# Initialising the sparse-token sum-of-squares column in the statistics tile for the final norm

A Trainium2 kernel in raw Bass, reviewed for correctness before it was run.

## The reference

~~~python
import jax, jax.numpy as jnp
from jax import lax
import numpy as np
D_MODEL = 2048
BATCH = 1
SEQ = 256
DEPTH = 1
MEM_LEN = 256
EPS = 1e-6
GN_EPS = 1e-5
ROPE_THETA = 10000.0
HEAD_DIM = 64
ATT_Q_HEADS = 16
ATT_KV_HEADS = 2
ATT_WIDTH = ATT_Q_HEADS * HEAD_DIM
WINDOW = 128
BLOCK = 128
RET_HEADS = 4
RET_HEAD_DIM = 256
RET_WIDTH = RET_HEADS * RET_HEAD_DIM
RET_CHUNK = 128
MIX_WIDTH = ATT_WIDTH + RET_WIDTH
ATT_KV_WIDTH = ATT_KV_HEADS * HEAD_DIM
IN_COLS = ATT_WIDTH + 2 * ATT_KV_WIDTH + 4 * RET_WIDTH
XATT_HEADS = 4
XATT_HEAD_DIM = 128
XATT_WIDTH = XATT_HEADS * XATT_HEAD_DIM
PEER_HEADS = 8
PEER_N_KEYS = 128
PEER_N_EXPERTS = PEER_N_KEYS * PEER_N_KEYS
PEER_QUERY_DIM = 256
PEER_HALF_DIM = PEER_QUERY_DIM // 2
PEER_TOPK = 16
PEER_TOKEN_BLOCK = 128
kernel_name = "hymba_swa_retnet_peer_hybrid"
def rmsnorm(x, g):
    xf = x.astype(jnp.float32)
    y = xf * lax.rsqrt(jnp.mean(xf * xf, axis=-1, keepdims=True) + EPS)
    return (y * g.astype(jnp.float32)).astype(x.dtype)
def rope(x, positions):
    dh = x.shape[-1]
    inv_freq = ROPE_THETA ** (-jnp.arange(0, dh, 2, dtype=jnp.float32) / dh)
    ang = positions.astype(jnp.float32)[..., None] * inv_freq
    cos = jnp.cos(ang)[:, :, None, :]
    sin = jnp.sin(ang)[:, :, None, :]
    xf = x.astype(jnp.float32)
    x1, x2 = xf[..., : dh // 2], xf[..., dh // 2:]
    out = jnp.concatenate([x1 * cos - x2 * sin, x2 * cos + x1 * sin], axis=-1)
    return out.astype(x.dtype)
def sliding_window_attention(q, k, v, sinks):
    B, S = q.shape[0], q.shape[1]
    nb = S // BLOCK
    G = ATT_Q_HEADS // ATT_KV_HEADS
    qb = q.reshape(B, nb, BLOCK, ATT_KV_HEADS, G, HEAD_DIM)
    kb = k.reshape(B, nb, BLOCK, ATT_KV_HEADS, HEAD_DIM)
    vb = v.reshape(B, nb, BLOCK, ATT_KV_HEADS, HEAD_DIM)
    pad = ((0, 0), (1, 0), (0, 0), (0, 0), (0, 0))
    kk = jnp.concatenate([jnp.pad(kb, pad)[:, :-1], kb], axis=2)
    vv = jnp.concatenate([jnp.pad(vb, pad)[:, :-1], vb], axis=2)
    scores = jnp.einsum('bnqhgd,bnkhd->bnhgqk', qb, kk).astype(jnp.float32) * (HEAD_DIM ** -0.5)
    qi = jnp.arange(BLOCK)[:, None] + BLOCK
    ki = jnp.arange(2 * BLOCK)[None, :]
    band = (qi - ki >= 0) & (qi - ki < WINDOW)
    blk = jnp.arange(nb)[:, None, None]
    valid = band[None] & ((blk > 0) | (ki[None] >= BLOCK))
    scores = jnp.where(valid[None, :, None, None], scores, -jnp.inf)
    sink = sinks.astype(jnp.float32).reshape(ATT_KV_HEADS, G)[None, None, :, :, None, None]
    sink = jnp.broadcast_to(sink, scores.shape[:-1] + (1,))
    probs = jax.nn.softmax(jnp.concatenate([scores, sink], axis=-1), axis=-1)[..., :-1]
    out = jnp.einsum('bnhgqk,bnkhd->bnqhgd', probs.astype(v.dtype), vv)
    return out.reshape(B, S, ATT_Q_HEADS, HEAD_DIM)
def retention(q, k, v):
    B, S = q.shape[0], q.shape[1]
    C = RET_CHUNK
    nc = S // C
    qc = q.astype(jnp.float32).reshape(B, nc, C, RET_HEADS, RET_HEAD_DIM)
    kc = k.astype(jnp.float32).reshape(B, nc, C, RET_HEADS, RET_HEAD_DIM) * (RET_HEAD_DIM ** -0.5)
    vc = v.astype(jnp.float32).reshape(B, nc, C, RET_HEADS, RET_HEAD_DIM)
    log_gamma = jnp.log1p(-jnp.exp2(-5.0 - jnp.arange(RET_HEADS, dtype=jnp.float32)))
    idx = jnp.arange(C, dtype=jnp.float32)
    diff = idx[:, None] - idx[None, :]
    decay = jnp.where(diff[None] >= 0, jnp.exp(jnp.maximum(diff, 0.0)[None] * log_gamma[:, None, None]), 0.0)
    inner = jnp.einsum('bnihd,bnjhd->bnhij', qc, kc) * decay[None, None]
    inner_out = jnp.einsum('bnhij,bnjhe->bnihe', inner, vc)
    zeta = jnp.exp((C - 1 - idx)[None, :] * log_gamma[:, None])
    xi = jnp.exp((idx + 1)[None, :] * log_gamma[:, None])
    kv = jnp.einsum('bnjhd,hj,bnjhe->bnhde', kc, zeta, vc)
    chunk_decay = jnp.exp(C * log_gamma)[None, :, None, None]
    def step(state, kv_n):
        return state * chunk_decay + kv_n, state
    init = jnp.zeros((B, RET_HEADS, RET_HEAD_DIM, RET_HEAD_DIM), jnp.float32)
    _, states = lax.scan(step, init, jnp.moveaxis(kv, 1, 0))
    states = jnp.moveaxis(states, 0, 1)
    cross = jnp.einsum('bnihd,hi,bnhde->bnihe', qc, xi, states)
    return (inner_out + cross).reshape(B, S, RET_HEADS, RET_HEAD_DIM)
def hybrid_mixer(xn, positions, w_in, sinks, att_gain, ret_gain, w_out):
    B, S, _ = xn.shape
    dt = xn.dtype
    h = xn @ w_in
    splits = [ATT_WIDTH, ATT_WIDTH + ATT_KV_WIDTH, ATT_WIDTH + 2 * ATT_KV_WIDTH]
    base = ATT_WIDTH + 2 * ATT_KV_WIDTH
    splits += [base + RET_WIDTH, base + 2 * RET_WIDTH, base + 3 * RET_WIDTH]
    qa, ka, va, qr, kr, vr, gr = jnp.split(h, splits, axis=-1)
    qa = rope(qa.reshape(B, S, ATT_Q_HEADS, HEAD_DIM), positions)
    ka = rope(ka.reshape(B, S, ATT_KV_HEADS, HEAD_DIM), positions)
    va = va.reshape(B, S, ATT_KV_HEADS, HEAD_DIM)
    oa = sliding_window_attention(qa, ka, va, sinks).astype(jnp.float32)
    oa = oa * lax.rsqrt(jnp.mean(oa * oa, axis=-1, keepdims=True) + EPS)
    oa = oa.reshape(B, S, ATT_WIDTH) * att_gain.astype(jnp.float32)
    qr = rope(qr.reshape(B, S, RET_HEADS, RET_HEAD_DIM), positions)
    kr = rope(kr.reshape(B, S, RET_HEADS, RET_HEAD_DIM), positions)
    vr = vr.reshape(B, S, RET_HEADS, RET_HEAD_DIM)
    orr = retention(qr, kr, vr)
    mu = jnp.mean(orr, axis=-1, keepdims=True)
    var = jnp.mean(jnp.square(orr - mu), axis=-1, keepdims=True)
    orr = ((orr - mu) * lax.rsqrt(var + GN_EPS)).reshape(B, S, RET_WIDTH) * ret_gain.astype(jnp.float32)
    orr = orr * jax.nn.silu(gr.astype(jnp.float32))
    y = jnp.concatenate([oa, orr], axis=-1).astype(dt)
    return y @ w_out
def memory_cross_attention(xn, memn, w_xq, w_xk, w_xv, w_xo):
    B, S, _ = xn.shape
    M = memn.shape[1]
    q = (xn @ w_xq).reshape(B, S, XATT_HEADS, XATT_HEAD_DIM)
    k = (memn @ w_xk).reshape(B, M, XATT_HEADS, XATT_HEAD_DIM)
    v = (memn @ w_xv).reshape(B, M, XATT_HEADS, XATT_HEAD_DIM)
    s = jnp.einsum('bshd,bmhd->bhsm', q, k).astype(jnp.float32) * (XATT_HEAD_DIM ** -0.5)
    p = jax.nn.softmax(s, axis=-1).astype(v.dtype)
    o = jnp.einsum('bhsm,bmhd->bshd', p, v).reshape(B, S, XATT_WIDTH)
    return o @ w_xo
def peer_ffn(xn, w_pq, sub_keys, expert_u, expert_v):
    B, S, D = xn.shape
    T = B * S
    xt = xn.reshape(T, D)
    q = (xt @ w_pq).reshape(T, PEER_HEADS, 2, PEER_HALF_DIM)
    s = jnp.einsum('thpd,hpkd->thpk', q, sub_keys).astype(jnp.float32)
    s1, i1 = lax.top_k(s[:, :, 0], PEER_TOPK)
    s2, i2 = lax.top_k(s[:, :, 1], PEER_TOPK)
    cand_s = (s1[..., :, None] + s2[..., None, :]).reshape(T, PEER_HEADS, PEER_TOPK * PEER_TOPK)
    cand_i = (i1[..., :, None] * PEER_N_KEYS + i2[..., None, :]).reshape(T, PEER_HEADS, PEER_TOPK * PEER_TOPK)
    top_s, top_pos = lax.top_k(cand_s, PEER_TOPK)
    experts = jnp.take_along_axis(cand_i, top_pos, axis=-1)
    gates = jax.nn.softmax(top_s, axis=-1).astype(xn.dtype)
    nblk = T // PEER_TOKEN_BLOCK
    hk = PEER_HEADS * PEER_TOPK
    def block(args):
        xb, eb, gb = args
        u = jnp.take(expert_u, eb, axis=0)
        act = jax.nn.gelu(jnp.einsum('tkd,td->tk', u, xb), approximate=False)
        v = jnp.take(expert_v, eb, axis=0)
        return jnp.einsum('tk,tkd->td', gb * act, v)
    y = lax.map(block, (xt.reshape(nblk, PEER_TOKEN_BLOCK, D),
                        experts.reshape(nblk, PEER_TOKEN_BLOCK, hk),
                        gates.reshape(nblk, PEER_TOKEN_BLOCK, hk)))
    return y.reshape(B, S, D)
def setup_inputs(seed: int = 0) -> dict:
    key = jax.random.key(seed)
    ks = jax.random.split(key, 24)
    nrm = jax.random.normal
    f32 = jnp.float32
    def gain(k, n):
        return 1.0 + 0.02 * nrm(k, (DEPTH, n), f32)
    x = nrm(ks[0], (BATCH, SEQ, D_MODEL), f32)
    mem = nrm(ks[1], (BATCH, MEM_LEN, D_MODEL), f32)
    offsets = jax.random.randint(ks[2], (BATCH, 1), 0, 4096, dtype=jnp.int32)
    positions = offsets + jnp.arange(SEQ, dtype=jnp.int32)[None, :]
    return {
        "x": x,
        "mem": mem,
        "positions": positions,
        "mix_norm_gain": gain(ks[3], D_MODEL),
        "w_in": nrm(ks[4], (DEPTH, D_MODEL, IN_COLS), f32) * D_MODEL ** -0.5,
        "att_sinks": nrm(ks[5], (DEPTH, ATT_Q_HEADS), f32),
        "att_out_gain": gain(ks[6], ATT_WIDTH),
        "ret_out_gain": gain(ks[7], RET_WIDTH),
        "w_out": nrm(ks[8], (DEPTH, MIX_WIDTH, D_MODEL), f32) * MIX_WIDTH ** -0.5,
        "cross_norm_gain": gain(ks[9], D_MODEL),
        "mem_norm_gain": gain(ks[10], D_MODEL),
        "w_xq": nrm(ks[11], (DEPTH, D_MODEL, XATT_WIDTH), f32) * D_MODEL ** -0.5,
        "w_xk": nrm(ks[12], (DEPTH, D_MODEL, XATT_WIDTH), f32) * D_MODEL ** -0.5,
        "w_xv": nrm(ks[13], (DEPTH, D_MODEL, XATT_WIDTH), f32) * D_MODEL ** -0.5,
        "w_xo": nrm(ks[14], (DEPTH, XATT_WIDTH, D_MODEL), f32) * XATT_WIDTH ** -0.5,
        "ffn_norm_gain": gain(ks[15], D_MODEL),
        "w_peer_q": nrm(ks[16], (DEPTH, D_MODEL, PEER_HEADS * PEER_QUERY_DIM), f32) * D_MODEL ** -0.5,
        "peer_sub_keys": nrm(ks[17], (DEPTH, PEER_HEADS, 2, PEER_N_KEYS, PEER_HALF_DIM), f32) * PEER_HALF_DIM ** -0.5,
        "peer_u": nrm(ks[18], (DEPTH, PEER_N_EXPERTS, D_MODEL), f32) * D_MODEL ** -0.5,
        "peer_v": nrm(ks[19], (DEPTH, PEER_N_EXPERTS, D_MODEL), f32) * (PEER_HEADS * PEER_TOPK) ** -0.5,
        "final_norm_gain": 1.0 + 0.02 * nrm(ks[20], (D_MODEL,), f32),
    }
def reference(x, mem, positions, mix_norm_gain, w_in, att_sinks, att_out_gain, ret_out_gain, w_out,
              cross_norm_gain, mem_norm_gain, w_xq, w_xk, w_xv, w_xo, ffn_norm_gain,
              w_peer_q, peer_sub_keys, peer_u, peer_v, final_norm_gain):
    for l in range(DEPTH):
        x = x + hybrid_mixer(rmsnorm(x, mix_norm_gain[l]), positions, w_in[l], att_sinks[l],
                             att_out_gain[l], ret_out_gain[l], w_out[l])
        x = x + memory_cross_attention(rmsnorm(x, cross_norm_gain[l]), rmsnorm(mem, mem_norm_gain[l]),
                                       w_xq[l], w_xk[l], w_xv[l], w_xo[l])
        x = x + peer_ffn(rmsnorm(x, ffn_norm_gain[l]), w_peer_q[l], peer_sub_keys[l], peer_u[l], peer_v[l])
    return rmsnorm(x, final_norm_gain)
_drawn_inputs = setup_inputs
def setup_inputs(seed=0):
    import zlib
    import numpy as np
    out = dict(_drawn_inputs(seed))
    spreads = {}
    factors = {'att_sinks': 8.0,
     'att_out_gain': 4.74,
     'ret_out_gain': 8.0,
     'cross_norm_gain': 8.0,
     'mem_norm_gain': 8.0,
     'ffn_norm_gain': 52.975,
     'final_norm_gain': 8.286}
    for name, (base, spread) in spreads.items():
        noise = np.random.default_rng([zlib.crc32(name.encode()), seed]).standard_normal(out[name].shape)
        drawn = base * np.exp(spread * noise) if base else spread * noise
        out[name] = __import__('jax').numpy.asarray(drawn.astype(out[name].dtype))
    for name, factor in factors.items():
        out[name] = (out[name] * factor).astype(out[name].dtype)
    return out
~~~

## The kernel before

This version read memory that it had not written, or went out of bounds:

~~~text
RuntimeError: Attempt to read data for sbuf tensor stats (id: 14) accessed memory that's partially uninitialized
~~~

Parts that the change does not touch are left out, as marked.

~~~python
from contextlib import ExitStack
import concourse.bass as bass
from concourse import mybir
F32 = mybir.dt.float32
F32R = mybir.dt.float32r
BF16 = mybir.dt.bfloat16
I32 = mybir.dt.int32
U32 = mybir.dt.uint32
ALU = mybir.AluOpType
ACT = mybir.ActivationFunctionType
AX = mybir.AxisListType.X
P = 128
T = 256
TB = T // P
D = 2048
DC = D // P
EPS = 1e-6
GN_EPS = 1e-5
HD, QH, KVH = 64, 16, 2
RH, RD = 4, 256
XH, XD = 4, 128
PH, NK, TOPK = 8, 128, 16
HP = 2 * PH
QA, KA, VA = 0, 1024, 1152
QR, KR, VR, GR = 1280, 2304, 3328, 4352
IN_COLS = 5376
PW = 1024
RAW, FIRST_LOADS = 6, 4
SPL, GPL = 3, 4
BODY = 12
X_CHUNKS = [slice(0, 2), slice(2, 4), slice(4, 8), slice(8, 12), slice(12, 16)]
IN_TILES = [(0, 512), (512, 512), (1024, 256)] + [(QR + 512 * n, 512) for n in range(8)]
W_IN = 0
W_XK = W_IN + DC * IN_COLS // PW
W_OUT = W_XK + 8
W_XQ = W_OUT + 32
W_XV = W_XQ + 8
W_XO = W_XV + 8
W_PQ = W_XO + 8
FRONT = W_PQ + 32
U0 = FRONT
V0 = U0 + 2 * NK
END = V0 + 2 * NK
assert FRONT % BODY == 0
N_IN = 9
N_XK = N_IN + 1
N_OUT = N_XK + 4
N_XQ = N_OUT + 1
N_XV = N_XQ + 1
N_XO = N_XV + 4
N_PQ = N_XO + 4
A_X, A_MEM, A_Y, A_X1, A_MEM2, A_O, A_X2, A_NORMED = 0, 8, 16, 24, 32, 40, 44, 52
T_Y, T_X1, T_X2 = 0, 8, 16
CHUNKS_PER_BODY = BODY // 2
C_TABLES, C_GATE = 48, 54
C_ONES = C_GATE - 2
GROUPS = 3
TS = P // GROUPS
TD = T - TS
PER = -(-P // GROUPS)
TOK_PAIRS = TD // 2
RING = 3
ACT_BANKS = 3
FOLD_BODY = 10
OPENING, SPARE_BLOCKS, VECTOR_LOW = 8, 5, 8
LAST_BODY = 2 * NK // BODY - 1
RESIDUAL = (FOLD_BODY * BODY + 2, LAST_BODY * BODY + 6)
GAINED_AT, ROWS_FROM, WEIGHTS_AT_PIECE, ROWS_UNTIL = 8, 9, 127, 240
ADDED_AT = (*range(244, 242 + 2 * GROUPS, 2), 251)
# ... lines 70 to 75 left out
PAIRS_PER_BODY = 10
assert CHUNKS_PER_BODY % ACT_BANKS == 0 and V0 % 2 == 0 and U0 % BODY == 0
U_BODIES = 2 * NK // BODY
REST = 2 * NK - U_BODIES * BODY
BIG = NK * T
H_AT = 0
XT_AT = 4096
ANG_AT = 8192
Y_AT = TB * IN_COLS
GN_AT = Y_AT + TB * D
QAT_AT = GN_AT + D
KT_AT = QAT_AT + 8 * T
P_AT = KT_AT + 2 * T
PT_AT = P_AT + 1088
KX_AT = P_AT + 2048
VX_AT = KX_AT + 1024
CS_AT = VX_AT + 1024
DEC_AT = CS_AT + 2 * TB * 160
MASK_AT = DEC_AT + 512
ZETA_AT = MASK_AT + 256
INV_AT = ZETA_AT + 8
XI_AT, QXI_AT = VX_AT, VX_AT + 512
QRT_AT = INV_AT + 160
KRT_AT = QRT_AT + RH * 512
IT_AT = KRT_AT + 2 * 512
ST_AT = IT_AT + RH * 256
KZ_AT = ST_AT + 2 * 512
SMALL_AT = KZ_AT + 2 * 256
IDENT_AT = BIG - P
IOTA_AT = IDENT_AT - P
GAIN_AT = IOTA_AT - 6 * DC
ONES_AT = SMALL_AT + 64
DIAG_AT = ONES_AT + P
RB_AT = DIAG_AT + T
BN_AT = RB_AT + T
assert BN_AT + 64 <= GAIN_AT
MEMT_AT = QAT_AT
MEM_AT = QRT_AT
assert MEMT_AT + DC * T <= KX_AT
X1_AT, QXT_AT, TMP_AT = 0, 8192, 4096
ZH_AT = Y_AT + 48
ZL_AT = ZH_AT + DC * T
XR_AT = QRT_AT
PX_AT, PXT_AT = 4096, 6144
HEAD_BANK = (0, 1, 2, 7)
NORM_STEPS = 4
QPT_AT = 19456
C_FREE = QPT_AT // TD
SK_AT = QPT_AT + HP * T
S_AT = SK_AT + HP * P
assert ZL_AT + DC * T <= QPT_AT and ZH_AT >= QXT_AT + XH * T and TMP_AT + DC * T <= ZH_AT
TK_AT = S_AT + TB * HP * P
SEL_AT = NK * TD
PICK_AT = SEL_AT + GROUPS * P
IDX_AT = PICK_AT + 3 * PER + 1
SUMS_AT = IDX_AT + PER
XG_AT = -(-(SUMS_AT + 2 * PER) // 64) * 64
LATE_AT = XG_AT + D
assert SK_AT <= SEL_AT and SUMS_AT + 2 * PER <= TK_AT and LATE_AT + ACT_BANKS * TD <= GAIN_AT
SS, VAR, ROOT, R = 0, 10, 20, 30
N_X, N_MEM, N_X1, N_X2, N_LAST = 0, 2, 4, 6, 8
A_SS, A_VAR, A_ROOT, A_R = 40, 72, 104, 136
R_VAR, R_ROOT, R_R = 168, 176, 184
MX, RV, UNREAD = 192, 216, 9
CM, NM, SM, CR, SC = 40, 48, 56, 64, 72
LAST_SS = 76
SPARSE_R, ONE = 19, 29
TOP = 80
# ... lines 144 to 146 left out
PI = 3.14159250
def hymba_layer(nc, x, mem, x_t, mem_t, pos, gain_cols, gain_rows, w_front, w_u, w_v, sub_keys, sinks,
                ident_d, iota_d, mask_d, decay_d, zeta_d, xi_d, inv_d, u_rows, v_rows, sparse_d, x2_dram, x2t_dram, out, out_rows):
    ctx = ExitStack()
    with ctx:
        def sb(name, shape, dt=F32):
            return ctx.enter_context(nc.sbuf_tensor(name, shape, dt))
        def sem(name):
            return ctx.enter_context(nc.semaphore(name))
        in_big = ExitStack()
        in_big.enter_context(nc.sbuf_tensor("below_z", [P, ZH_AT], F32))
        zh = in_big.enter_context(nc.sbuf_tensor("zh", [P, DC, T], F32R))
        zl = in_big.enter_context(nc.sbuf_tensor("zl", [P, DC, T], F32R))
# ... lines 160 to 167 left out
        i2_table = of_u.enter_context(nc.sbuf_tensor("i2_table", [P, T], F32))
        hot2_rows = of_u.enter_context(nc.sbuf_tensor("hot2_rows", [P, 2, 2, 2, P], F32R))
        of_u.enter_context(nc.sbuf_tensor("hot_skew", [P, 16], F32))
        hot1_row = of_u.enter_context(nc.sbuf_tensor("hot1_row", [P, 2, P], F32R))
# ... lines 172 to 174 left out
        x_parts = first.enter_context(nc.sbuf_tensor("x_parts", [P, 2, DC, T], F32R))
# ... lines 176 to 179 left out
        ps = ctx.enter_context(nc.psum_tensor("ps", [P, 8, 512], F32))
# ... lines 181 to 197 left out
        H = at(H_AT, TB, IN_COLS)
        Y = at(Y_AT, TB, D)
        QAT = at(QAT_AT, 8, T)
        KT = at(KT_AT, KVH, T)
        PR = at(P_AT, 1088)
        PT = at(PT_AT, 8, P)
        KX = at(KX_AT, XH, T)
        VX = at(VX_AT, TB, XH * XD)
        CS = at(CS_AT, 2, TB, 160)
        DEC = at(DEC_AT, RH, P)
        MASK = at(MASK_AT, 2, P)
        ZETA = at(ZETA_AT, RH)
        XI = at(XI_AT, RH, P)
        QXI = at(QXI_AT, 2, 2, P)
        INV = at(INV_AT, 160)
        QRT = at(QRT_AT, RH, 2, T)
        KRT = at(KRT_AT, 2, 2, T)
        IT = at(IT_AT, RH, TB, P)
        ST = at(ST_AT, 2, 2, RD)
        KZ = at(KZ_AT, 2, RD)
        SINK = at(SMALL_AT, QH)
        POSI = at(SMALL_AT + 16, TB).bitcast(I32)
        POSF = at(SMALL_AT + 18, TB)
        NEG_SINK = at(SMALL_AT + 24, QH)
        ANG = at(ANG_AT, 3, TB * 160)
        TURN = at(ANG_AT + 1280, 2, TB * 160).bitcast(I32)
        XT = at(XT_AT, DC, T)
        XT_SQ, X_SUM = at(Y_AT, DC, T), at(QAT_AT, T)
        MEMT = at(MEMT_AT, DC, T)
        GAIN = at(GAIN_AT, 6, DC)
        ONES = at(ONES_AT, P)
        DIAG = at(DIAG_AT, TB, P)
        RB = at(RB_AT, T)
        BN = at(BN_AT, TB * RH, 6)
        MV = at(BN_AT + 48, TB * RH, 2)
        TMP = at(TMP_AT, DC, T)
        X1 = at(X1_AT, TB, D)
        XR = at(XR_AT, TB, D)
        QXT = at(QXT_AT, XH, T)
        WARM = at(QRT_AT, 512)
        PX = at(PX_AT, XH * TB, T)
        PXT = at(PXT_AT, XH, TB, T)
        QPT = at(QPT_AT, HP, T)
        SK = at(SK_AT, HP, NK)
        S = at(S_AT, TB * PH, 2 * NK)
        W = at(0, NK, TD)
        SEL = at(SEL_AT, GROUPS, P)
        PICK = at(PICK_AT, 3 * PER + 1)
        PICK_GATE, PICK_R = at(PICK_AT + 2 * PER, PER), at(PICK_AT + 3 * PER, 1)
        IDX, SUMS, WEIGHTS = (at(IDX_AT + k * PER, PER) for k in range(3))
        X_GAINED = at(XG_AT, D)
        X_S = x2_back[:, 0]
        ROW = [x2_back[:, 1], gather_low[:, 0], gather_low[:, 1]]
        X2_BACK = [x2_back[:, h, 0:8 * TD].rearrange("p (a b) -> p a b", a=8) for h in range(2)]
        FIRST = X2_BACK[0]
        LATE = at(LATE_AT, ACT_BANKS, TD)
        SUM_SQ, ONE_SQ = (at(LATE_AT + k * TD, TD) for k in range(2))
        Y_S, ADDEND = X_GAINED[0:TS], [ROW[1 + k % 2][0:TS] for k in range(GROUPS + 1)]
        SQ, OUT = at(0, DC, TD), at(DC * TD, DC, TD)
        SECOND = at(2 * DC * TD, 8, TD)
        LAST_VAR, LAST_ROOT, LAST_R = (at(10240 + k * TD, TD) for k in range(3))
        LAST_T, LAST_R_PS = ps[:, 1, 0:TD], ps[:, 2, 0:TD]
        LAST_ONES = at(12288, P)
# ... lines 261 to 440 left out
        def _(act):
# ... lines 442 to 585 left out
                act.wait_ge(sums_joined, k0 + (c + 1))
                nc.scalar.activation(ps[:, c % ACT_BANKS, 0:TD], LATE[:, c % ACT_BANKS, :], ACT.Gelu).then_inc(gelu_done, 1)
            for j in range(BODY):
                high(j, 0, U0)
                for what, k in ACT_POINTS.get(U0 + j, ()):
                    do[what](k)
                if j == 4:
                    act.wait_ge(x2_out, 16)
                if j % 2 == 1 and j >= 5:
                    gelu(0, j // 2 - 2)
            def body(i):
                for j in range(BODY):
                    high(j, i, U0)
                    if j % 2 == 1:
                        gelu(i * CHUNKS_PER_BODY - ACT_BANKS, j // 2 - 2 + ACT_BANKS)
            with act.Fori(1, C_TABLES // CHUNKS_PER_BODY - 1) as i:
                body(i)
            act.wait_ge(top_ready, 1)
            act.dma_start(SEL, sparse_d.rearrange("p (a b) -> p a b", a=GROUPS)).then_inc(sparse_in, 16)
            GE = at(TK_AT, TB * PH, TOPK)
            nc.scalar.activation(GE, GE, ACT.Exp).then_inc(top_exp, 1)
            body(C_TABLES // CHUNKS_PER_BODY - 1)
            with act.Fori(C_TABLES // CHUNKS_PER_BODY, C_GATE // CHUNKS_PER_BODY) as i:
                body(i)
            with act.Fori(C_GATE // CHUNKS_PER_BODY, NK // CHUNKS_PER_BODY) as i:
                for j in range(BODY):
                    high(j, i, U0)
                    if j % 2 == 1:
                        gelu_in_place(i * CHUNKS_PER_BODY - ACT_BANKS, j // 2 - 2 + ACT_BANKS)
            for j in range(NK // CHUNKS_PER_BODY * BODY, 2 * NK):
                high(j, 0, U0)
                if j % 2 == 1:
                    gelu_in_place(0, j // 2 - 2)
            def high_v(i, j):
                high(j, i, V0)
            def gated_high(k0, j):
                nc.scalar.activation(gate_parts[:, j % GPL, 0, :], W[:, k0 + j, :], ACT.Copy).then_inc(ghi_done, 1)
            high_v(0, 0)
            gelu_in_place(0, NK - 2)
            act.wait_ge(gated, TOK_PAIRS)
            gated_high(0, 0)
            gated_high(0, 1)
            high_v(0, 1)
            act.wait_ge(used, V0)
            gelu_in_place(0, NK - 1)
            high_v(0, 2)
            gated_high(0, 2)
            gated_high(0, 3)
            def load_addend(k):
                source = x2_dram if k == GROUPS - 1 else X_GAINED[(k + 1) * TS:(k + 2) * TS, :]
                act.dma_start(ADDEND[k], source).then_inc(group_in[k], 16)
            def load_back(h):
                act.dma_start(X2_BACK[h], x2t_dram[:, 8 * h:8 * h + 8, :]).then_inc(x2_in, 16)
            for j in range(3, BODY):
                high_v(0, j)
                if j == 4:
                    act.wait_ge(act_taken, NK)
                if j == 3:
                    for g in range(GROUPS):
                        act.dma_start(X_S[g * TS:(g + 1) * TS, :], x2_dram).then_inc(x_s_in, 16)
                    act.dma_start(X_GAINED, gain_rows[0].partition_broadcast(P)).then_inc(gain_s_in, 16)
                gated_high(0, j + 1)
            with act.Fori(1, FOLD_BODY - 1) as i:
                for j in range(BODY):
                    high_v(i, j)
                    gated_high(i * BODY, j + 1)
            for j in range(BODY):
                high_v(FOLD_BODY - 1, j)
                gated_high((FOLD_BODY - 1) * BODY, j + 1)
                if j == 6:
                    load_back(0)
            for j in range(BODY):
                high_v(FOLD_BODY, j)
                gated_high((FOLD_BODY * BODY + j + 1) % NK - (j + 1), j + 1)
                if j == 5:
                    act.wait_ge(rows_taken, PER)
                    nc.scalar.activation(WEIGHTS, SUMS, ACT.Gelu, scale=PICK_R).then_inc(sparse_gelu, 1)
            with act.Fori(FOLD_BODY + 1, LAST_BODY - 1) as i:
                for j in range(BODY):
                    high_v(i, j)
                    gated_high(i * BODY - NK, j + 1)
            for j in range(BODY):
                high_v(LAST_BODY - 1, j)
                gated_high((LAST_BODY - 1) * BODY - NK, j + 1)
            for j in range(BODY):
                high_v(LAST_BODY, j)
                gated_high(LAST_BODY * BODY - NK, j + 1)
                if j == 0:
                    load_back(1)
                if j == 1:
                    act.wait_ge(rows_taken, 2 * PER)
                    load_addend(0)
                    load_addend(1)
                if j == 6:
                    for k in range(2, GROUPS):
                        act.wait_ge(group_added, k - 1)
                        load_addend(k)
                if j == 8:
                    act.wait_ge(group_added, GROUPS - 1)
                    act.dma_start(ADDEND[GROUPS], gain_rows[1].partition_broadcast(TS)).then_inc(last_gain_s_in, 16)
            for j in range(2 * NK // BODY * BODY, 2 * NK):
                high_v(0, j)
                if j + 1 < 2 * NK:
                    gated_high(-NK, j + 1)
                for c in range((j % 4) * 2, (j % 4) * 2 + 2):
                    act.wait_ge(first_squared, c + 1)
                    nc.scalar.activation(FIRST[:, c, :], FIRST[:, c, :], ACT.Copy, scale=GAIN[:, 5, c:c + 1]).then_inc(first_gained, 1)
            root(10, VAR + N_LAST, ROOT + N_LAST, 1)
            nc.scalar.activation(stats[:, UNREAD:UNREAD + 1], stats[:, VAR + N_LAST:VAR + N_LAST + 1], ACT.Abs_reciprocal_sqrt)
            act.wait_ge(glo_done, NK)
            for c in range(8):
                act.wait_ge(second_joined, c + 1)
                nc.scalar.activation(SQ[:, c, :], SECOND[:, c, :], ACT.Square).then_inc(sq_act, 1)
            act.wait_ge(var_ready, 11)
            nc.scalar.activation(LAST_ROOT, LAST_VAR, ACT.Abs_reciprocal_sqrt).then_inc(root_ready, 1)
            for count, m0, m1 in ((1, 0, 2), (2, 2, SPARE_BLOCKS)):
                act.wait_ge(y_first, count)
                act.dma_start(out[:, m0:m1, :], OUT[:, m0:m1, :]).then_inc(out_done, 16)
        @block.vector
        def _(dve):
            n = [0]
            def step(ins):
                n[0] += 1
                ins.then_inc(dve_step, 1)
                dve.wait_ge(dve_step, n[0])
            def inverse_root(count, var, rt, to, cols, ready=None, scratch=None):
                v, t, r = stats[:, var:var + cols], stats[:, rt:rt + cols], stats[:, to:to + cols]
                dve.wait_ge(root_ready, count)
                if scratch is not None:
                    nc.vector.reciprocal(ps[:, scratch, 0:cols], t)
                step(nc.vector.reciprocal(r, t))
                if scratch is not None:
                    t = ps[:, scratch, 0:cols]
                    step(nc.vector.tensor_tensor(t, t, r, ALU.mult))
                    step(nc.vector.tensor_tensor(t, t, v, ALU.mult))
                    step(nc.vector.tensor_scalar(t, t, -0.5, 1.5, ALU.mult, ALU.add))
                    ins = nc.vector.tensor_tensor(r, t, r, ALU.mult)
                    if ready is None:
                        step(ins)
                    else:
                        ins.then_inc(ready, 1)
                    return
                step(nc.vector.tensor_tensor(t, r, r, ALU.mult))
                step(nc.vector.tensor_tensor(t, t, v, ALU.mult))
                step(nc.vector.tensor_scalar(t, t, -0.5, 1.5, ALU.mult, ALU.add))
                ins = nc.vector.tensor_tensor(r, r, t, ALU.mult)
                if ready is None:
                    step(ins)
                else:
                    ins.then_inc(ready, 1)
            def variances(which):
                if which == N_X:
                    dve.wait_ge(x_sums_out, 1)
                    sums = ps[:, 6, 0:TB]
                else:
                    dve.wait_ge(squares, which)
                    sums = stats[:, SS + which:SS + which + 2]
                nc.vector.tensor_scalar(stats[:, VAR + which:VAR + which + 2], sums, 1.0 / D, EPS, ALU.mult, ALU.add).then_inc(var_ready, 1)
            def inverse_rms(count, which, scratch=None):
                inverse_root(count, VAR + which, ROOT + which, R + which, 2, scratch=scratch)
            def split_low(v, b, count=1):
                dve.wait_ge(xh_ready, v + b + 1)
                hi, lo = (zh, zl) if v == A_X2 else (xh, xl)
                for m in (2 * b, 2 * b + 1):
                    ins = nc.vector.scalar_tensor_tensor(lo[:, m, :], act_source(v, m), GAIN[:, gain_of[v], m:m + 1],
                                                         hi[:, m, :], ALU.mult, ALU.subtract)
                ins.then_inc(xl_ready, count)
            def diagonal(which):
                for tb in range(TB):
                    ins = nc.vector.tensor_scalar(DIAG[:, tb, :], ident, stats[:, R + which + tb:R + which + tb + 1], None, ALU.mult)
                ins.then_inc(diag_ready, 1)
            def inverse_by_token(count, bank):
                dve.wait_ge(rb_ready, count)
                nc.vector.tensor_copy(RB, bank).then_inc(rb_out, 1)
                dve.wait_ge(rb_out, count)
            nc.vector.memset(WARM, 0.0).then_inc(warm_ready, 1)
            dve.wait_ge(gain_in, 16)
            split_low(A_X, 0)
            for part, ready, done in ((slice(0, PW // 2), hi_half, lo_half), (slice(PW // 2, PW), hi_done, lo_done)):
                dve.wait_ge(ready, 1)
                nc.vector.tensor_tensor(wlo[:, 0, part], raw[:, 0, part], whi[:, 0, part], ALU.subtract).then_inc(done, 1)
            for b in range(1, VECTOR_LOW):
                split_low(A_X, b)
                dve.wait_ge(hi_done, b + 1)
                nc.vector.tensor_tensor(wlo[:, b % SPL, :], raw[:, b % RAW, :], whi[:, b % SPL, :], ALU.subtract).then_inc(lo_done, 1)
            nc.vector.memset(stats[:, ONE:ONE + 1], 1.0)
            dve.wait_ge(xt_squared, 4)
            nc.vector.reduce_sum(X_SUM, XT_SQ.rearrange("p m t -> p t m"), AX).then_inc(x_summed, 1)
            dve.wait_ge(angle_in, 2 * 16)
            step(nc.vector.tensor_copy(POSF, POSI))
            for tb in range(TB):
                ins = nc.vector.tensor_scalar(ANG[:, 2, tb * 160:(tb + 1) * 160], INV, POSF[:, tb:tb + 1], None, ALU.mult)
            step(ins)
            turns = ps[:, 4:6, 0:TB * 160]
            for k, shift in ((0, 0.0), (1, 0.25)):
                ins = nc.vector.tensor_scalar(turns[:, k, :], ANG[:, 2, :], 0.15915494309189535, shift, ALU.mult, ALU.add)
            step(ins)
            step(nc.vector.tensor_copy(TURN, turns))
            variances(N_X)
            step(nc.vector.tensor_copy(turns, TURN))
            both = ANG[:, 2, :].unsqueeze(1).broadcast_to([P, 2, TB * 160])
            step(nc.vector.scalar_tensor_tensor(ANG[:, 0:2, :], turns, -C1, both, ALU.mult, ALU.add))
            step(nc.vector.scalar_tensor_tensor(ANG[:, 0:2, :], turns, -C2, ANG[:, 0:2, :], ALU.mult, ALU.add))
            step(nc.vector.scalar_tensor_tensor(turns, turns, -C3, ANG[:, 0:2, :], ALU.mult, ALU.add))
            step(nc.vector.tensor_scalar(turns[:, 1, :], turns[:, 1, :], PI / 2, None, ALU.add))
            nc.vector.tensor_scalar(ANG[:, 0:2, :], turns, PI, -PI, ALU.min, ALU.max).then_inc(angles, 1)
            inverse_rms(1, N_X)
            def memory_inverse(_):
                dve.wait_ge(const_in, 6 * 16)
                step(nc.vector.tensor_copy(iota[:, :], IOTA_F32))
                step(nc.vector.tensor_scalar(NEG_SINK, SINK, -1.0, None, ALU.mult))
                variances(N_MEM)
                inverse_rms(2, N_MEM)
                nc.vector.memset(ONES, 1.0)
                dve.wait_ge(ident_in, 16)
                diagonal(N_MEM)
            def turned(t, heads, half, tab, out):
                x = [ps[:, 2 * (t % 2) + tb, 0:heads * 2 * half].rearrange("p (n two f) -> p n two f", two=2, f=half)
                     for tb in range(TB)]
                crossed = [at(GN_AT + 512 * tb, heads, 2, half) for tb in range(TB)]
                r = [stats[:, R + N_X + tb:R + N_X + tb + 1] for tb in range(TB)]
                sin, cos = ([CS[:, k, tb, tab:tab + half].unsqueeze(1) for tb in range(TB)] for k in range(2))
                for tb in range(TB):
                    for k in range(2):
                        ins = nc.vector.scalar_tensor_tensor(crossed[tb][:, :, k, :], x[tb][:, :, 1 - k, :], r[tb],
                                                             sin[tb].broadcast_to([P, heads, half]), ALU.mult, ALU.mult)
                step(ins)
                for tb in range(TB):
                    for k in range(2):
                        ins = nc.vector.scalar_tensor_tensor(x[tb][:, :, k, :], x[tb][:, :, k, :], r[tb],
                                                             cos[tb].broadcast_to([P, heads, half]), ALU.mult, ALU.mult)
                step(ins)
                for tb in range(TB):
                    for k, op in ((0, ALU.subtract), (1, ALU.add)):
                        ins = out(tb, k, x[tb][:, :, k, :], crossed[tb][:, :, k, :], op)
                return ins
            def in_tile(t):
                c0, w = IN_TILES[t]
                dve.wait_ge(used, TILE_END[t])
                if t == 0:
                    dve.wait_ge(sincos, 1)
                plain = 0 if t < 2 or 3 <= t < 7 else P if t == 2 else w
                for tb in range(TB):
                    if plain:
                        ins = nc.vector.tensor_scalar(H[:, tb, c0 + w - plain:c0 + w], ps[:, 2 * (t % 2) + tb, w - plain:w],
                                                      stats[:, R + N_X + tb:R + N_X + tb + 1], None, ALU.mult)
                if t == 2:
                    def twice(tb, k, x, other, op):
                        to = at(P_AT + tb * KVH * P, KVH, 2, HD)[:, :, :, k * HD // 2:(k + 1) * HD // 2]
                        shape = [P, KVH, 2, HD // 2]
                        return nc.vector.tensor_tensor(to, x.unsqueeze(2).broadcast_to(shape), other.unsqueeze(2).broadcast_to(shape), op)
                    ins = turned(t, KVH, HD // 2, 0, twice)
                elif t < 7:
                    half, tab = (HD // 2, 0) if t < 2 else (RD // 2, 32)
                    def in_place(tb, k, x, other, op):
                        to = H[:, tb, c0:c0 + w].rearrange("p (n two f) -> p n two f", two=2, f=half)
                        return nc.vector.tensor_tensor(to[:, :, k, :], x, other, op)
                    ins = turned(t, w // (2 * half), half, tab, in_place)
                ins.then_inc(tile_out, 1)
                dve.wait_ge(tile_out, 1 + t)
            def qk_copies(g):
                dve.wait_ge(qk_T, g + 1)
                b = 4 if g == 0 else 6
                if g == 0:
                    nc.vector.tensor_copy(KT, ps[:, 6, :].rearrange("p (a b) -> p a b", a=2))
                nc.vector.tensor_copy(QAT[:, 4 * g:4 * g + 4, :],
                                      ps[:, b:b + 2, :].rearrange("p a (b c) -> p (a b) c", b=2)).then_inc(qk_copied, 1)
            def softmax_in(b):
                g, tb, h0, h1, w = BATCH[b]
                m = h1 - h0
                pr = PR[:, 0:m * (w + 1)].rearrange("p (a b) -> p a b", a=m)[:, :, 0:w]
                src = ps[:, 4:6, :].rearrange("p a b -> p (a b)")[:, 0:m * w].rearrange("p (a b) -> p a b", a=m)
                mask = MASK.rearrange("p a b -> p (a b)")[:, 2 * P - w:2 * P].unsqueeze(1).broadcast_to([P, m, w])
                dve.wait_ge(scores, b + 1)
                if b:
                    dve.wait_ge(p_T, b)
                nc.vector.scalar_tensor_tensor(pr, src, HD ** -0.5, mask, ALU.mult, ALU.add).then_inc(scores_read, 1)
                dve.wait_ge(scores_read, b + 1)
                mx = stats[:, MX:MX + m]
                step(nc.vector.reduce_max(mx, pr, AX))
                mx2 = mx.rearrange("p (b a) -> p b a", b=2)
                neg_sink = NEG_SINK[:, h0:h1].rearrange("p (a b) -> p b a", b=2)
                nc.vector.scalar_tensor_tensor(mx2, mx2, -1.0, neg_sink, ALU.mult, ALU.min).then_inc(exp_in, 1)
            def softmax_sum(b):
                g, tb, h0, h1, w = BATCH[b]
                m = h1 - h0
                dve.wait_ge(exp_out, b + 1)
                r = stats[:, RV + 8 * (b % 2):RV + 8 * (b % 2) + m]
                step(nc.vector.reciprocal(r, r))
            def o_rows(b):
                g, tb, h0, h1, w = BATCH[b]
                m = h1 - h0
                dve.wait_ge(o_ready, b + 1)
                r = stats[:, RV + 8 * (b % 2):RV + 8 * (b % 2) + m]
                nc.vector.tensor_tensor(Y[:, tb, h0 * HD:h1 * HD].rearrange("p (a b d) -> p a b d", b=2, d=HD),
                                        ps[:, 6, 0:m * HD].rearrange("p (a b d) -> p a b d", b=2, d=HD),
                                        r.rearrange("p (b a) -> p a b", b=2).unsqueeze(3).broadcast_to([P, m // 2, 2, HD]),
                                        ALU.mult).then_inc(o_out, 1)
            def p_copies(b):
                dve.wait_ge(p_T, b + 1)
                nc.vector.tensor_copy(PT, ps[:, 6:8, :].rearrange("p a (b c) -> p (a b) c", b=4)).then_inc(p_copied, 1)
            def r_copies(r):
                dve.wait_ge(r_T, r + 1)
                if r >= 2:
                    dve.wait_ge(ret_o, r - 1)
                q = ps[:, 4, :].rearrange("p (a b) -> p a b", a=2)
                nc.vector.tensor_copy(QRT[:, r], q)
                nc.vector.tensor_tensor(QXI[:, r % 2], q[:, :, P:T], XI[:, r, :].unsqueeze(1).broadcast_to([P, 2, P]), ALU.mult)
                nc.vector.tensor_copy(KRT[:, r % 2], ps[:, 5, :].rearrange("p (a b) -> p a b", a=2)).then_inc(r_copied, 1)
            def inner_decay(r):
                dve.wait_ge(inner, r + 1)
                nc.vector.tensor_tensor(IT[:, r], ps[:, 6 + r % 2, 0:T].rearrange("p (a b) -> p a b", a=TB),
                                        DEC[:, r, :].unsqueeze(1).broadcast_to([P, TB, P]), ALU.mult).then_inc(inner_out, 1)
            def kz_rows(r):
                if r >= 2:
                    dve.wait_ge(state, r - 1)
                nc.vector.tensor_scalar(KZ[:, r % 2, :], H[:, 0, KR + r * RD:KR + (r + 1) * RD], ZETA[:, r:r + 1],
                                        None, ALU.mult).then_inc(kz_ready, 1)
            def state_copy(r):
                dve.wait_ge(state, r + 1)
                nc.vector.tensor_copy(ST[:, r % 2], ps[:, 5, :].rearrange("p (a b) -> p a b", a=2)).then_inc(state_out, 1)
            SQA = at(GN_AT, 2, 1024)
            def att_variances(_):
                dve.wait_ge(o_out, len(BATCH))
                step(nc.vector.tensor_tensor(SQA, Y[:, :, 0:1024], Y[:, :, 0:1024], ALU.mult))
                ms = stats[:, A_SS:A_SS + 32].rearrange("p (a b) -> p a b", a=TB)
                for tb in range(TB):
                    ins = nc.vector.reduce_sum(ms[:, tb, :], SQA[:, tb, :].rearrange("p (a b) -> p a b", a=QH), AX)
                step(ins)
                nc.vector.tensor_scalar(stats[:, A_VAR:A_VAR + 32], stats[:, A_SS:A_SS + 32], 1.0 / HD, EPS,
                                        ALU.mult, ALU.add).then_inc(var_ready, 1)
            def att_norm(_):
                inverse_root(3, A_VAR, A_ROOT, A_R, 32)
                for tb in range(TB):
                    ya = Y[:, tb, 0:1024].rearrange("p (a b) -> p a b", a=QH)
                    r = stats[:, A_R + 16 * tb:A_R + 16 * tb + 16]
                    ins = nc.vector.tensor_tensor(ya, ya, r.unsqueeze(2).broadcast_to([P, QH, HD]), ALU.mult)
                ins.then_inc(y_ready, 1)
            def ret_moments(r):
                dve.wait_ge(ret_o, r + 1)
                for tb in range(TB):
                    ins = nc.vector.bn_stats(BN[:, r * TB + tb, :], ps[:, 6 + r % 2, tb * RD:(tb + 1) * RD])
                step(ins)
                for tb in range(TB):
                    ins = nc.vector.bn_aggr(MV[:, r * TB + tb, :], BN[:, r * TB + tb, :])
                step(ins)
                nc.vector.tensor_scalar(stats[:, R_VAR + TB * r:R_VAR + TB * r + TB], MV[:, TB * r:TB * r + TB, 1], GN_EPS, None,
                                        ALU.add).then_inc(var_ready, 1)
            def ret_rows(r):
                inverse_root(4 + r, R_VAR + TB * r, R_ROOT + TB * r, R_R + TB * r, TB)
                for tb in range(TB):
                    k = r * TB + tb
                    ins = nc.vector.tensor_scalar(Y[:, tb, 1024 + r * RD:1024 + (r + 1) * RD], ps[:, 6 + r % 2, tb * RD:(tb + 1) * RD],
                                                  MV[:, k, 0:1], stats[:, R_R + k:R_R + k + 1], ALU.subtract, ALU.mult)
                ins.then_inc(ret_o_out, 1)
            def gated_rows(k):
                dve.wait_ge(ret_o_out, 2 * k + 2)
                dve.wait_ge(gate_ready, k + 1)
                for tb in range(TB):
                    y = Y[:, tb, 1024 + 512 * k:1024 + 512 * (k + 1)]
                    ins = nc.vector.tensor_tensor(y, ps[:, 2 * ((9 + k) % 2) + tb, :], y, ALU.mult)
                ins.then_inc(y_ready, 1)
            def memory_keys(_):
                dve.wait_ge(used, W_XK + 8)
                nc.vector.tensor_tensor(KX, ps[:, 2:6, 0:T], RB.unsqueeze(1).broadcast_to([P, XH, T]), ALU.mult).then_inc(tile_out, 1)
            do = {"tile": in_tile, "memory": memory_inverse, "qk": qk_copies, "sin": softmax_in, "ssum": softmax_sum,
                  "o": o_rows, "pt": p_copies, "rc": r_copies, "dec": inner_decay, "kz": kz_rows,
                  "st": state_copy, "att": att_variances, "att_norm": att_norm,
                  "moments": ret_moments, "ret_rows": ret_rows, "gated": gated_rows, "keys": memory_keys,
                  "mem": lambda b: split_low(A_MEM, b), "y": lambda b: split_low(A_Y, b),
                  "rb": lambda _: inverse_by_token(1, ps[:, 7, 0:T])}
# ... lines 957 to 1090 left out
            ROWS = TB * PH
            GE = small(ROWS, TOPK)
            CH = small(2, ROWS * TOPK)
# ... lines 1094 to 1098 left out
            LOW = -3.0e38
# ... lines 1100 to 1293 left out
            for j in range(2, 2 * NK):
# ... lines 1295 to 1322 left out
                if j == 252:
                    dve.wait_ge(group_added, GROUPS)
                    step(nc.vector.tensor_tensor_reduce(ADDEND[GROUPS - 1], Y_S, Y_S, 1.0, 0.0, ALU.mult, ALU.add,
                                                        stats[0:TS, SPARSE_R:SPARSE_R + 1]))
                    nc.vector.tensor_scalar(stats[:, VAR + N_LAST:VAR + N_LAST + 1], stats[:, SPARSE_R:SPARSE_R + 1], 1.0 / D, EPS,
                                            ALU.mult, ALU.add).then_inc(var_ready, 1)
            assert done == 2 * PER
# ... lines 1330 to 1355 left out
        def _(pe):
# ... lines 1357 to 1668 left out
            CH = at(TK_AT + 256, 2, T)
            GE = at(TK_AT, T)
# ... lines 1671 to 1794 left out
BATCH = [(g, tb, h0, h1, w) for g in range(KVH) for tb, h0, h1, w in
         ((0, 8 * g, 8 * g + 8, P), (1, 8 * g, 8 * g + 4, 2 * P), (1, 8 * g + 4, 8 * g + 8, 2 * P))]
TILE_END = []
# ... lines 1798 to 1801 left out
PE_POINTS = {_half(3, 0): [("qk", 0)], _half(3, 1): [("qk", 1), ("s", 0)]}
# ... lines 1803 to 1814 left out
ACT_POINTS = {}
# ... lines 1816 to 1867 left out
DVE_ORDER = [("tile", 0), ("tile", 1), ("memory", 0), ("tile", 2), ("rb", 0), ("qk", 0), ("tile", 3), ("qk", 1), ("sin", 0)]
# ... lines 1869 to 1892 left out
def kernel(**inputs):
# ... lines 1894 to 1920 left out
    arrays = {
# ... lines 1922 to 1928 left out
        "c_ident": np.eye(P, dtype=np.float32), "c_iota": np.tile(i.astype(np.float32), (P, 1)),
        "c_mask": np.where(mask, 0.0, -1e30).astype(np.float32).reshape(P, 2 * P),
        "c_decay": decay.astype(np.float32).transpose(1, 0, 2).reshape(P, RH * P),
        "c_zeta": zeta.astype(np.float32), "c_xi": np.tile(xi.T.astype(np.float32).reshape(1, RH * P), (P, 1)),
# ... lines 1933 to 1937 left out
    args = [nc.dram_tensor(f"in_{k}", v.shape, mybir.dt.from_np(v.dtype), kind="ExternalInput").ap()
            for k, v in arrays.items()]
    x2_dram = nc.dram_tensor("x2_scratch", (TS, D), F32, kind="Internal").ap()
    x2t_dram = nc.dram_tensor("x2t_scratch", (P, DC, TD), F32, kind="Internal").ap()
    out = nc.dram_tensor("out_0", (P, DC, TD), F32, kind="ExternalOutput").ap()
    out_rows = nc.dram_tensor("out_1", (TS, D), F32, kind="ExternalOutput").ap()
# ... lines 1944 to 1948 left out
~~~

## The change

The last RMS norm of the 42 sparse-path tokens takes its sum of squares from a reduction that fills only the first `TS` partitions of one column of `stats`. The variance, square root and reciprocal that follow run over all 128 partitions. The change sets the whole column to 1.0 early in the vector engine's program, in a slot next to the `ONE` memset. The unused partitions then hold a harmless finite number, and the reduction later overwrites the 42 partitions that matter.

~~~diff
--- before.py
+++ after.py
@@ -767,8 +767,9 @@
             for b in range(1, VECTOR_LOW):
                 split_low(A_X, b)
                 dve.wait_ge(hi_done, b + 1)
                 nc.vector.tensor_tensor(wlo[:, b % SPL, :], raw[:, b % RAW, :], whi[:, b % SPL, :], ALU.subtract).then_inc(lo_done, 1)
+            nc.vector.memset(stats[:, SPARSE_R:SPARSE_R + 1], 1.0)
             nc.vector.memset(stats[:, ONE:ONE + 1], 1.0)
             dve.wait_ge(xt_squared, 4)
             nc.vector.reduce_sum(X_SUM, XT_SQ.rearrange("p m t -> p t m"), AX).then_inc(x_summed, 1)
             dve.wait_ge(angle_in, 2 * 16)
~~~

## The check

The check is the build for the chip, then a run in the instruction-level simulator with its race detector on. The run must end, and the outputs must be finite and agree with the reference within bounds. The ways it can end:

A. it passes
B. a data race: two accesses to the same memory (SBUF, PSUM or DRAM) that nothing orders, a PSUM bank conflict among them
C. a semaphore race: a wait that different increments can meet, or an increment or clear that is not ordered with a wait and can change what the wait sees
D. deadlock or hang: instructions wait on each other for ever, whether the build finds the cycle, the simulator stops, or the run times out
E. NaN or inf turns up in an output or on the way
F. wrong values: finite, but they differ from the reference by more than the check allows
G. a read of memory that was never written or still holds another tile's data, or an access out of bounds
H. the build refuses the kernel: no space, an operand or instruction that the hardware rules do not allow, or a check of the builder such as low-precision accumulation
I. the chip stops the program with an error

## The review, before the run

**The earlier failure.** `TS = P // GROUPS` is 42. At `j == 252`, `tensor_tensor_reduce` writes `stats[0:TS, SPARSE_R:SPARSE_R + 1]`. The next instruction reads `stats[:, SPARSE_R:SPARSE_R + 1]` on all 128 partitions. Rows 42 to 127 had no writer in the code shown, which matches "partially uninitialized" on `stats`. The new memset covers all 128 rows of that column, so this read is closed.

**Column overlap.** `SPARSE_R` is 19.
- `variances` writes `VAR + which` for two columns. With `which` at most 6, that is columns 10 to 17.
- `VAR + N_LAST` is 18, `ROOT` covers 20 to 28, and `ONE` is 29.
- `SS` uses 2 to 7, `UNREAD` is 9, and `R` starts at 30.

No visible writer or reader of column 19 comes before the tail. The early 1.0 should therefore survive in rows 42 to 127 and be replaced in rows 0 to 41.

**Does 1.0 leak into the sum?** The reduction passes `1.0, 0.0, ALU.mult, ALU.add`, so its start value is the literal 0.0 and not the old column. Rows 0 to 41 get the plain sum of squares. The other rows give 1/2048 + 1e-6, about 4.9e-4, whose root and reciprocal are finite. Only `TS` rows reach `out_rows`.

**Ordering of the memset.** It has no increment of its own, like the `ONE` memset after it. Later vector instructions carry increments that the engine waits on, beginning with `step(nc.vector.tensor_copy(POSF, POSI))`. Many such waits separate it from `j == 252`. The kernel already relies on a later completion covering earlier ones on this engine, as in `split_low`, where only the last instruction increments. The Trainium skill's VectorE page warns that a same-engine read after write needs a semaphore or an intervening op. The reduction is wrapped in `step`, so the variance read is ordered too.

**Semaphores.** The change adds no increment and no wait, so every count stands. `var_ready` rises by one each for `N_X`, `N_MEM` and attention, and by four for retention. With one each for x1 and x2, the sparse variance is the tenth, which matches `root(10, VAR + N_LAST, ROOT + N_LAST, 1)`. The transposed path then waits for 11.

**Readers after the fix.** ACT reads `VAR + N_LAST` on all partitions, once in `root` and once in the `Abs_reciprocal_sqrt` into `UNREAD`. The variance op writes all 128 rows, so neither read is partial.

**Addend buffers.** `ADDEND` alternates `ROW[1], ROW[2], ROW[1], ROW[2]`.
- `load_addend(2)` waits for `group_added` 1, after `ADDEND[0]` is used.
- The gain load into `ADDEND[3]` waits for 2, after `ADDEND[1]` is used.
- The reduction's throwaway output goes to `ADDEND[2]` after `dve.wait_ge(group_added, GROUPS)`, so it overwrites consumed data.

**Progress.** ACT loads the third addend at block 246 and the gain at block 248. `ADDED_AT` is 244, 246, 251. Each ACT wait looks back to an earlier addition, so no cycle shows. A memset cannot add one.

**Build rules.** Shape, dtype and engine match the accepted `ONE` memset.

**Least trusted place.** The omitted tail after `j == 252`: the sparse inverse root, the gain and the output stores. If the old run stopped at that read, this code was never executed in the earlier version. A second partial read, an unordered reuse of a row buffer or a wrong scale there would show only now. The visible tail instructions are consistent. Numerics of the top-k and sparse split are also hidden, but the change does not touch them.

Chances: A 77%, B 6%, C 2%, D 2%, E 1%, F 5%, G 6%, H 1%, I 0%.

Forecast: A.

## The result

The version passed the check. It also gave the right result on a Trainium2 chip.

## Why

**The unwritten rows.** `TS = P // GROUPS` is 128 // 3 = 42. At `j == 252` the `tensor_tensor_reduce` puts its sum into `stats[0:TS, SPARSE_R:SPARSE_R + 1]`, which is 42 rows. The `tensor_scalar` after it reads `stats[:, SPARSE_R:SPARSE_R + 1]`, which is 128 rows. The version before stopped with "accessed memory that's partially uninitialized" on `stats`. This version differs by one line, `nc.vector.memset(stats[:, SPARSE_R:SPARSE_R + 1], 1.0)`, and passes. The pair of runs therefore places the fault in this column, and the printed reader that fits is that `tensor_scalar`.

**The value keeps its place.** `SPARSE_R` is 19. The variance column beside it is `VAR + N_LAST` = 18, and the printed `variances` calls write two columns starting no higher than 16 if `N_X2` = 6 is the largest base. The square roots start at 20, `ROOT + N_LAST` is 28, and `ONE` is 29. No printed instruction writes column 19 between the memset and the reduction.

**The sum is not polluted.** The reduction is given `1.0, 0.0, ALU.mult, ALU.add`, so it starts from 0.0 and replaces rows 0 to 41. Rows 42 to 127 keep 1.0, and their variance is 1/2048 + 1e-6, about 4.9e-4. That is positive, so a square root and a reciprocal of it stay finite. `out_rows` is declared `(TS, D)`, so it has no place for the other rows.

**Order.** The memset carries no increment. It precedes many vector instructions that do carry one and are waited on, the first of the `step` kind being `step(nc.vector.tensor_copy(POSF, POSI))`. The reduction is itself inside `step`, so the variance instruction starts after the sum has landed. The variance then raises `var_ready`, and ACT's `root(10, VAR + N_LAST, ROOT + N_LAST, 1)` comes after it if that 10 is the count it waits for. The body of `root` is left out. The change adds no wait and no increment, so no count moves.

**The reduction's discarded product.** It goes to `ADDEND[GROUPS - 1]`, which is `ROW[1][0:TS]`. `dve.wait_ge(group_added, GROUPS)` stands before it, and the gain load goes to `ADDEND[GROUPS]`, which is `ROW[2]`. The two do not meet.

**Slips that would have broken it (all not run).**
- A memset of `stats[0:TS, ...]` would leave rows 42 to 127 unwritten and bring back the same error.
- A memset placed between the reduction and the variance instruction, in a `step` of its own, would replace the 42 sums by 1.0 and give wrong values.
- Narrowing only the source and result of the `tensor_scalar` to 42 rows would move the fault. ACT's `Abs_reciprocal_sqrt` into `UNREAD` reads `stats[:, VAR + N_LAST:VAR + N_LAST + 1]` on all rows.
- A fill below about -0.002 would make the variance of the spare rows negative. A plain square root of it would not be a usable number; which function `root` applies is in lines left out.

**Not settled.** The error names the tensor but not the instruction or the column. The printed run does not show how far the earlier version got. The final inverse root and the row stores of the sparse tokens are in lines left out; that they are right is known from the pass and not from reading.

## On a chip

This version also gave the right result on a Trainium2 chip, so nothing is left open for that run. The Trainium skill's VectorE page reports stale reads between two consecutive vector instructions with no semaphore, and says a semaphore or one intervening vector instruction removes them. By the code, the memset has many vector instructions between it and its reader, and the reduction has a `step`.

## The review in hindsight

The forecast was right. The deciding step was to set the writer's 42 rows against the reader's 128 and to see that the memset covers "all 128 rows of that column". It then closed two ways such a fill can do harm: another user of column 19, and the 1.0 entering the sum, answered by the literal 0.0 among the reduction's arguments. It also followed the fill one instruction further, to ACT's reads of `VAR + N_LAST`, and found that column fully written.

One count leaned on unseen code: "With one each for x1 and x2" supplies the eighth and ninth `var_ready` increments from lines left out. The printed threshold of 10 in `root` supports it but does not prove it. The doubt it kept, a second fault in the tail that the earlier run might not have reached, was reasonable and did not come true.

## What to carry to other kernels

When an instruction writes part of a column and a later one reads the whole, compare the two partition ranges, then follow the spare rows through every further reader. For a fill that repairs such a read, check four things: it covers all rows read, it is ordered before the partial write and before the reader, no other use of those columns intervenes, and its value stays harmless through the arithmetic that follows. Check too that the partial write replaces the fill and does not accumulate onto it.
